# A change to a kernel

A Trainium2 kernel in raw Bass for eight cores. Each change is traced through the code before it is run; then its result is given, and at the end why.

## The inputs

From the reference program:

~~~python
D_MODEL = 1024
BATCH = 4
SEQ = 8192
DEPTH = 1
HEAD_DIM = 64
ATTN_HEADS = 8
KV_HEADS = 2
Q_PER_KV = ATTN_HEADS // KV_HEADS
WINDOW = 128
BLOCK = 128
ATTN_WIDTH = ATTN_HEADS * HEAD_DIM
KV_WIDTH = KV_HEADS * HEAD_DIM
POOL_WINDOWS = (2, 4, 8, 16)
POOL_GROUPS = len(POOL_WINDOWS)
POOL_WIDTH = D_MODEL - ATTN_WIDTH
POOL_GROUP_DIM = POOL_WIDTH // POOL_GROUPS
MIX_WIDTH = ATTN_WIDTH + POOL_WIDTH
IN_WIDTH = ATTN_WIDTH + 2 * KV_WIDTH + POOL_WIDTH
D_FF = ((8 * D_MODEL // 3 + 127) // 128) * 128
N_MOD = 9
ALPHA = (2.0 * DEPTH) ** 0.25
BETA = (8.0 * DEPTH) ** -0.25
LN_EPS = 1e-5
NEG_INF = -1e30
kernel_name = "hybrid_swa_sink_pool_macaron_deepnorm_adaln"
def setup_inputs(seed: int = 0) -> dict:
    key = jax.random.key(seed)
    ks = jax.random.split(key, 24)
    L, D, F = DEPTH, D_MODEL, D_FF
    nrm = lambda k, shape, s: jax.random.normal(k, shape, jnp.float32) * s
    col_scale = jnp.concatenate([
        jnp.ones((ATTN_WIDTH + KV_WIDTH,), jnp.float32),
        jnp.full((KV_WIDTH + POOL_WIDTH,), BETA, jnp.float32)])
    return {
        "x": nrm(ks[0], (BATCH, SEQ, D), 1.0),
        "c": nrm(ks[1], (BATCH, D), 1.0),
        "w_ada": nrm(ks[2], (L, D, N_MOD * D), 0.5 * D ** -0.5),
        "b_ada": nrm(ks[3], (L, N_MOD * D), 0.02),
        "ffn1_w_gate": nrm(ks[4], (L, D, F), D ** -0.5),
        "ffn1_w_up": nrm(ks[5], (L, D, F), BETA * D ** -0.5),
        "ffn1_w_down": nrm(ks[6], (L, F, D), BETA * F ** -0.5),
        "ln1_g": 1.0 + nrm(ks[7], (L, D), 0.02),
        "ln1_b": nrm(ks[8], (L, D), 0.02),
        "w_in": nrm(ks[9], (L, D, IN_WIDTH), D ** -0.5) * col_scale,
        "attn_sinks": nrm(ks[10], (L, ATTN_HEADS), 0.5),
        "pool_w_mix": nrm(ks[11], (L, POOL_GROUPS, POOL_GROUP_DIM, POOL_GROUP_DIM), POOL_GROUP_DIM ** -0.5),
        "pool_scale": 1.0 + nrm(ks[12], (L, POOL_WIDTH), 0.1),
        "w_out": nrm(ks[13], (L, MIX_WIDTH, D), BETA * MIX_WIDTH ** -0.5),
        "ln2_g": 1.0 + nrm(ks[14], (L, D), 0.02),
        "ln2_b": nrm(ks[15], (L, D), 0.02),
        "ffn2_w_gate": nrm(ks[16], (L, D, F), D ** -0.5),
        "ffn2_w_up": nrm(ks[17], (L, D, F), BETA * D ** -0.5),
        "ffn2_w_down": nrm(ks[18], (L, F, D), BETA * F ** -0.5),
        "ln3_g": 1.0 + nrm(ks[19], (L, D), 0.02),
        "ln3_b": nrm(ks[20], (L, D), 0.02),
    }
~~~

## The kernel

This version passes the check below. Parts that the changes do not touch are left out, as marked.

~~~python
import numpy as np
import ml_dtypes
from contextlib import ExitStack
import concourse.bass as bass
import concourse.mybir as mybir
from concourse.bass_utils import run_bass_kernel_spmd
F32 = mybir.dt.float32
BF16 = mybir.dt.bfloat16
ALU = mybir.AluOpType
AF = mybir.ActivationFunctionType
D = 1024
FF = 2816
NFC = 22
SEQ = 8192
NOWN = 32
NBLK = 33
TOK_OWN = 4096
ALPHA = 2.0 ** 0.25
LN_EPS = 1e-5
EPS_POST = LN_EPS / (ALPHA * ALPHA)
POOL_WINDOWS = (2, 4, 8, 16)
PG = 2048
NPAGE = 33
GSC = (0.5 / ALPHA, 1.0 / ALPHA, 0.5 / ALPHA)
TILES0 = [[4 * t + i for i in range(4)] for t in range(6)] + [[24 + 3 * t + i for i in range(3)] for t in range(3)]
TILES1 = [[4 * t + i for i in range(4)] for t in range(8)]
MIX_TILES = [[4 * t + 1 + j for j in range(4)] for t in range(8)]
MODS = range(2, 8)
DOT_FC = (3, 4, 7, 8, 11, 12, 15, 16)
class Tally:
    def __init__(self, nc, es, known):
        self.nc, self.es, self.known = nc, es, known
        self.sem, self.value, self.now = {}, {}, {}
    def named(self, name):
        if name not in self.sem:
            self.sem[name] = self.es.enter_context(self.nc.semaphore("s_" + name))
            self.value[name] = 0
        return self.sem[name]
    def up(self, name, key=None, by=1):
        s = self.named(name)
        self.value[name] += by
        assert (name, key) not in self.now, (name, key)
        self.now[name, key] = self.value[name]
        return s, by
    def at(self, name, key=None):
        s = self.named(name)
        return s, (self.known[name, key] if self.known else 1)
class Banks:
    def __init__(self):
        self.stamp, self.clock, self.taken = [0] * 8, 0, [[] for _ in range(8)]
    def pick(self, n):
        best = None
        for b in range(0, 8, n):
            key = max(self.stamp[b:b + n]) + (4 if n == 1 and self.stamp[b] >= 0 and self.stamp[b ^ 1] >= 0 else 0)
            if min(self.stamp[b:b + n]) >= 0 and (best is None or key < best[0]):
                best = (key, b)
        for i in range(best[1], best[1] + n):
            self.stamp[i] = -1
        return best[1]
    def give(self, b, n, *events):
        self.clock += 1
        for i in range(b, b + n):
            self.stamp[i] = self.clock
            self.taken[i] = list(events)
def gu_page(f, fc):
    return fc if f == 0 else (11 + fc if fc < 8 else 14 + fc if fc < 19 else fc)
def dn_page(f, fc):
    return 22 + fc // 2 if f == 0 else fc // 2
def dn_off(f, fc):
    return (22 * PG if f == 0 else 0) + fc * D
def row_steps(f, t, fc):
    tiles = TILES0 if f == 0 else TILES1
    if t + 1 == len(tiles) or (f == 0 and t == 1):
        return []
    first, step = (10, 3) if (f, t) == (0, 0) else (8, 3) if (f, t) == (1, 0) else (5, 4)
    j, ph = divmod(fc - first, step)
    return [("r%d" % (ph + 1), tiles[t + 1][j])] if fc >= first and ph < 2 and j < len(tiles[t + 1]) else []
# ... lines 78 to 90 left out
def down_steps(f, t, b, h):
    blks = (TILES0 if f == 0 else TILES1)[t]
    if f == 1:
        return ([("p3", blks[b - 1])] if b else []) if h == 0 else [("p1", blks[b]), ("p2", blks[b])]
    if h == 0:
        return [("p3", blks[b - 1]), ("p4", blks[b - 1])] if b else []
    if t == len(TILES0) - 1 and b == len(blks) - 1:
        return [("p5", blks[b - 1]), ("p6", blks[b - 1])]
    return [("p5", blks[b - 1]), ("p1", blks[b]), ("p6", blks[b - 1]), ("p2", blks[b])] if b else [("p1", blks[b]), ("p2", blks[b])]
def seam_steps(n):
    return {0: [("p1", 32), ("p2", 32)], 1: [("p3", 32), ("p4", 32)], 2: [("p5", 32), ("p6", 32)]}.get(n, [])
def row_slot(j):
    return 4 - j % 2
def row_ends(blks):
    return [[b for j, b in enumerate(blks) if j % 2 == i][-1] for i in range(2)]
def stat_slot(f, blk, second):
    if (f, blk) == (0, 32):
        return 6 + second
    k = [b.index(blk) for b in (TILES0 if f == 0 else TILES1) if blk in b][0]
    return 2 * (k % 2) + second
def mix_slot(n):
    return (n + 3) % 5
def e_slot(n):
    return n % 2 + (2 if n < 2 else 0)
def raw_slot(T):
    return min(T, 1) + 2
PLAN = [([("k", 4)], [("q", 0), ("q", 1)]), ([("q", 2), ("q", 3)], []), ([("v", 0)], [("v", 1)]), ([("v", 2)], [("v", 3)])]
CASTS = {n: [("g", (n + 4) % 17)] for n in range(15)}
CASTS.update({20: [("g", 17)], 23: [("g", 2)], 25: [("g", 3)], 24: [("g", 18)], 26: [("g", 21)], 28: [("d", i) for i in range(5)], 30: [("g", 19)],
              31: [("g", 20), ("d", 9), ("d", 10)]})
def build_program():
    known, spot = {}, {}
    build_once(known, spot)
    return build_once(known, spot)
def build_once(known, spot):
    nc = bass.Bass("TRN2", target_bir_lowering=False)
    def din(name, shape, dt=F32):
        return nc.dram_tensor(name, list(shape), dt, kind="ExternalInput").ap()
# ... lines 129 to 133 left out
    wdn_d = [din(f"wdn{f}", [NFC, 128, D]) for f in range(2)]
    lng_d = [din(f"lng{i}", [1, D]) for i in range(3)]
    lnb_d = [din(f"lnb{i}", [1, D]) for i in range(3)]
    w_in_d = din("w_in", [128, 8 * 1280])
    w_out_d = din("w_out", [8, 128, D])
    wmixT_d = din("wmixT", [128, 4 * 128])
    small_d = din("small", [128, 9])
    ident_d = din("ident", [128, 128], BF16)
    masks_d = din("masks", [128, 3 * 128], BF16)
    amat_d = din("amat", [128, 12 * 128], BF16)
    out_c = nc.dram_tensor("out_c", [NOWN, 128, D], F32, kind="ExternalOutput").ap()
    scr_x1 = nc.dram_tensor("scr_x1", [NBLK, 128, D], F32).ap()
    scr_x2 = nc.dram_tensor("scr_x2", [NOWN, 128, D], F32).ap()
    scr_n = [nc.dram_tensor(f"scr_n{i}", [NBLK, 128, D], BF16).ap() for i in range(3)]
    scr_g = [nc.dram_tensor(f"scr_g{i}", [1, D], F32).ap() for i in range(3)]
    with ExitStack() as es:
        tally = Tally(nc, es, known)
        up, at = tally.up, tally.at
        bank = Banks()
        def sb(name, shape, dt=F32):
            return es.enter_context(nc.sbuf_tensor("t_" + name, list(shape), dt))
        W = sb("W", [128, NPAGE * PG], BF16)
# ... lines 156 to 173 left out
        mhalf = sb("mhalf", [128, 1])
        mv = sb("mv", [128, 8, 2])
        rs = sb("rs", [128, 8, 2])
        ps = es.enter_context(nc.psum_tensor("ps", [128, 8, 512], F32))
        aT = aTt[:].rearrange("p (f n) -> p f n", n=512)
        nrow = [nn[:, i * D:(i + 1) * D] for i in range(3)]
        nwide = nn[:, 0:2 * D].bitcast(F32)
        def turned(v):
            return v.rearrange("p (j k n) -> p k j n", j=4, n=32)
        def pair(b):
            return ps[:, b:b + 2, :].rearrange("p a n -> p (a n)")
        def page(p, n=1):
            return W[:, p * PG:(p + n) * PG]
        AO = 5120
        E_v = [v.rearrange("p (j k n) -> p j k n", j=2, k=2)
               for v in [aTt[:, AO + i * 2048:AO + 2048 + i * 2048] for i in range(2)] + [page(17), page(18)]]
        attn_v = [aTt[:, 9216 + i * 512:9728 + i * 512].rearrange("p (c n) -> p c n", n=128) for i in range(2)]
        pool_v = [aTt[:, 10240 + i * 512:10752 + i * 512].rearrange("p (c n) -> p c n", n=128) for i in range(2)]
        vp = W[:, 9 * PG:9 * PG + 6 * 640].rearrange("p (s n) -> p s n", n=640)
        kT = W[:, 19 * PG:19 * PG + 1024].rearrange("p (s n) -> p s n", n=128)
        amat = W[:, 20 * PG:20 * PG + 1536].rearrange("p (s n) -> p s n", n=128)
        masks = W[:, 20 * PG + 1536:20 * PG + 1920].rearrange("p (s n) -> p s n", n=128)
        qT = [page(21).rearrange("p (c n) -> p c n", n=512), nn[:, 0:2 * D].rearrange("p (c n) -> p c n", n=512)]
        win_v = page(0, 5).rearrange("p (k n) -> p k n", n=1280)
        wo_v = page(5, 4).rearrange("p (c n) -> p c n", n=D)
        den = sgt[:].rearrange("p a n -> p (a n)").bitcast(F32)
        x0_v = [aTt[:, 11264 - 2048 * (i + 1):11264 - 2048 * i].bitcast(F32) for i in range(4)]
        n0_v = [nrow[0], nrow[1], nrow[2], aTt[:, 0:D]]
        stage = [page(17 + j).bitcast(F32) for j in range(16)]
        x2_v = [page(p).bitcast(F32) for p in (31, 32)]
        H = [v.rearrange("p (g k n) -> p g k n", k=8, n=32) for v in (hT[:], nrow[2], page(11, 2), page(13, 2))]
        halo = W[:, 19 * PG + 1024:20 * PG].rearrange("p (k n) -> p k n", k=8)
        mixed_v = [v.rearrange("p (k n) -> p k n", k=8) for v in (page(15, 2), page(11, 2), hT[:], aTt[:, 0:4096])]
        def mod_v(T):
            return halo if T < 0 else mixed_v[T if T < 2 else 2 + T % 2]
        gspot = [(lng[:], "lng"), (lnb[:], "lnb"), (gate[:], "gate"), (nwide, "nwide")]
        last0 = len(TILES0) - 1
        def tensor(e):
            def take(n):
                b = bank.pick(n)
                for name, key in bank.taken[b] + (bank.taken[b + 1] if n == 2 and bank.taken[b + 1] != bank.taken[b] else []):
                    e.wait_ge(*at(name, key))
                return b
            def gateup(f, t, fc, T, rows_wait=None):
# ... lines 218 to 228 left out
                else:
                    for gu in range(2):
                        for kc in range(8):
                            o = p * PG + gu * 1024 + kc * 128
                            ins = e.matmul(ps[:, b + gu, 0:T], lhsT=W[:, o:o + 128], rhs=H[0][:, 0:T // 32, kc, :], start=(kc == 0), stop=(kc == 7))
                ins.then_inc(*up("gateup", (f, t, fc)))
                bank.give(b, 2, ("act", (f, t, fc)))
            def down(f, b, h, k, lo, hi):
                for fc in range(lo, hi):
                    o = dn_off(f, fc) + h * 512
                    ins = e.matmul(ps[:, k, :], lhsT=aT[:, fc, b * 128:(b + 1) * 128], rhs=W[:, o:o + 512], start=(fc == 0), stop=(fc == NFC - 1))
                return ins
            def proj_qk(T, c, nb=4):
                b = take(1)
                spot["qk", T, c] = b
                if c == 4 and T < 1:
                    e.wait_ge(*at("w_in"))
                if c == 4:
                    if T > 0:
                        e.wait_ge(*at("h_act", ("mix", T, 7 if T == 1 else 6)))
                        if T > 1:
                            e.wait_ge(*at("h_dve", ("mix", T, 7)))
                    else:
                        e.wait_ge(*(at("h_dve", ("mix", T, 7)) if T < 0 else at("h_act", ("mix", T, 7))))
                n = nb * 128
                for kc in range(8):
                    ins = e.matmul(ps[:, b, 0:n], lhsT=win_v[:, kc, c * 128:(c + 1) * 128], rhs=mod_v(T)[:, kc, :], start=(kc == 0), stop=(kc == 7))
                ins.then_inc(*up("proj", (T, c)))
                bank.give(b, 1, ("qk", (T, c)))
            def proj_v(T, j, blk):
                b = take(2)
                spot["v", blk] = b
                for kc in range(8):
                    for h in range(2):
                        ins = e.matmul(ps[:, b + h, 0:320], lhsT=mod_v(T)[:, kc, j * 128:(j + 1) * 128], rhs=win_v[:, kc, 640 + h * 320:960 + h * 320],
                                       start=(kc == 0), stop=(kc == 7))
                ins.then_inc(*up("values", blk))
                bank.give(b, 2, ("vcopy", blk))
            def scores(n):
# ... lines 268 to 272 left out
                for jj in range(2):
                    sl = (n - 1 + jj) % 8
                    b = take(2)
                    spot["sc", n, jj] = b
                    for kv in range(2):
                        ins = e.matmul(ps[:, b + kv, :].rearrange("p (c q) -> p c q", c=4), lhsT=kT[kv * 64:(kv + 1) * 64, sl, :],
                                       rhs=qT[qb][kv * 64:(kv + 1) * 64, :, (n % 4) * 128:(n % 4 + 1) * 128], start=True, stop=True)
                    ins.then_inc(*up("scores", (n, jj)))
                    bank.give(b, 2, ("exp", (n, jj)))
            def attend(n):
                gb, ie = n + 1, e_slot(n)
                sp_, sc_ = (gb - 1) % 6, gb % 6
                b = take(2)
                spot["at", n] = b
                e.wait_ge(*at("mask", (n, 1)))
                for jj in range(2):
                    for kv in range(2):
                        ins = e.matmul(ps[kv * 64:(kv + 1) * 64, b + 1, :], lhsT=ones[:], rhs=E_v[ie][:, jj, kv, :], start=(jj == 0), stop=(jj == 1))
                ins.then_inc(*up("denom", n))
                e.wait_ge(*at("vcopy", gb))
                for jj, sl in ((0, sp_), (1, sc_)):
                    for kv in range(2):
                        ins = e.matmul(ps[kv * 64:(kv + 1) * 64, b, :], lhsT=vp[:, sl, kv * 64:(kv + 1) * 64], rhs=E_v[ie][:, jj, kv, :],
                                       start=(jj == 0), stop=(jj == 1))
                ins.then_inc(*up("numer", n))
                b2 = take(1)
                spot["pool", n] = b2
                if n == 0:
                    e.wait_ge(*at("mix_ld", "masks"))
                a0 = 8 if n == 0 else 4
                for g in range(4):
                    e.matmul(ps[:, b2, g * 128:(g + 1) * 128], lhsT=vp[:, sp_, 128 + g * 128:256 + g * 128], rhs=amat[:, g, :], start=True, stop=False)
                    ins = e.matmul(ps[:, b2, g * 128:(g + 1) * 128], lhsT=vp[:, sc_, 128 + g * 128:256 + g * 128], rhs=amat[:, a0 + g, :],
                                   start=False, stop=True)
                ins.then_inc(*up("pools", n))
                bank.give(b2, 1, ("pcopy", n))
                bank.give(b, 2, ("attn", n))
            def mix_out(n):
                b = take(2)
                spot["out", n] = b
                e.wait_ge(*at("pcopy", n))
                e.wait_ge(*at("attn", n))
                if n == 0:
                    e.wait_ge(*at("fold", 7))
                for h in range(2):
                    for c in range(8):
                        l = attn_v[n % 2][:, c, :] if c < 4 else pool_v[n % 2][:, c - 4, :]
                        ins = e.matmul(ps[:, b + h, :], lhsT=l, rhs=wo_v[:, c, h * 512:(h + 1) * 512], start=(c == 0), stop=(c == 7))
                ins.then_inc(*up("mixed", n))
                bank.give(b, 2, ("resid", ("mix", n)))
            def fold(c):
                b = take(2)
                spot["fold", c] = b
                if c == 0:
                    e.wait_ge(*at("wmix", 3))
                e.wait_ge(*at(f"xld{c % 3}", ("fold", c)))
                for h in range(2):
                    ins = e.matmul(ps[:, b + h, :], lhsT=xs[3][:, c * 128:(c + 1) * 128], rhs=xs[c % 3][:, h * 512:(h + 1) * 512], start=True, stop=True)
                ins.then_inc(*up("folded", c))
                bank.give(b, 2, ("fold", c))
            def seam(b, h):
                if (b, h) == (0, 0):
                    proj_qk(-1, 4, 1)
                    proj_v(-1, 0, 0)
                    proj_qk(0, 4)
                elif (b, h) == (0, 1):
                    proj_qk(0, 0)
                    proj_qk(0, 1)
                elif (b, h) == (1, 0):
                    proj_qk(0, 2)
                    proj_qk(0, 3)
                    proj_v(0, 0, 1)
                elif (b, h) == (1, 1):
                    scores(0)
                    proj_v(0, 1, 2)
                elif (b, h) == (2, 0):
                    scores(1)
                    proj_v(0, 2, 3)
            e.wait_ge(*at("const", "small"))
            e.wait_ge(*at("rows0", 3))
            for q in range(2):
# ... lines 354 to 356 left out
                for j in range(4):
                    kc = 4 * q + j
                    for i in range(4):
                        ins = e.transpose(out=tv[:, j, i * 128:(i + 1) * 128], in_=n0_v[i][:, kc * 128:(kc + 1) * 128], identity=ident[:])
                ins.then_inc(*up("turned", q))
                bank.give(b, 2, ("h_act", ("ffn", 0, 0, 4 * q + 1)), ("h_dve", ("ffn", 0, 0, 4 * q + 3)))
            for f, tiles in ((0, TILES0), (1, TILES1)):
# ... lines 364 to 431 left out
        def scalar(e):
            def silu(f, t, fc):
                T = len((TILES0 if f == 0 else TILES1)[t]) * 128
                i, b = fc % 2, spot.get(("gu", f, t, fc), 0)
                e.wait_ge(*at("gateup", (f, t, fc)))
                if fc >= 2:
                    e.wait_ge(*at("act", (f, t, fc - 2)))
                elif t:
                    e.wait_ge(*at("act", (f, t - 1, NFC - 2 + fc)))
                e.activation(out=sgt[:, i, 0:T], in_=ps[:, b, 0:T], func=AF.Silu).then_inc(*up("silu", (f, t, fc)))
            def modulate(stage, mi, hb, nb, kcs):
                for kc in kcs:
                    v = H[hb][:, 0:4 * nb, kc, :]
                    e.wait_ge(*at(f"hT{hb}", stage + (3,)))
                    e.activation(out=v, in_=v, func=AF.Identity, scale=msc[:, 3 * mi + 1, kc:kc + 1],
                                 bias=msc[:, 3 * mi, kc:kc + 1]).then_inc(*up("h_act", stage + (kc,)))
            def mix_modulate(T, kcs):
                k = raw_slot(T)
                e.wait_ge(*at(f"hT{k}", ("mix", T, 3)))
                if T == 2:
                    e.wait_ge(*at("gateup", (0, last0, 21)))
                elif T == 3:
                    e.wait_ge(*at("down", (0, last0, 2, 1)))
                elif T > 3:
                    e.wait_ge(*at("values", 4 * T - 4))
                for kc in kcs:
                    e.activation(out=mod_v(T)[:, kc, :].rearrange("p (g n) -> p g n", n=32), in_=H[k][:, :, kc, :], func=AF.Identity,
                                 scale=msc[:, 4, kc:kc + 1], bias=msc[:, 3, kc:kc + 1]).then_inc(*up("h_act", ("mix", T, kc)))
            def store_row(f, blk, k):
                e.wait_ge(*at("flip", ("row", f, blk)))
                e.dma_start(out=scr_n[2 * f][blk], in_=xs[k][:].bitcast(BF16)[:, 0:D]).then_inc(*up(f"rst{k}", (f, blk), 16))
            def sums(i, x, d, tag):
                e.activation(out=d, in_=x, func=AF.Identity, accum_out=ss[:, i, 0:1]).then_inc(*up("s_sum", tag))
                e.wait_ge(*at("s_sum", tag))
                e.activation(out=ss[:, i, 0:1], in_=ss[:, i, 0:1], func=AF.Copy, scale=-1.0 / D).then_inc(*up("s_mean", tag))
                e.wait_ge(*at("s_mean", tag))
                e.activation(out=d, in_=x, func=AF.Square, bias=ss[:, i, 0:1], accum_out=ss[:, i, 1:2]).then_inc(*up("s_sq", tag))
            def normed(i, x, d, tag):
                e.wait_ge(*at("s_root", tag))
                e.activation(out=ss[:, i, 3:4], in_=ss[:, i, 0:1], func=AF.Copy, scale=ss[:, i, 2:3]).then_inc(*up("s_off", tag))
                e.wait_ge(*at("s_off", tag))
                return e.activation(out=d, in_=x, func=AF.Identity, scale=ss[:, i, 2:3], bias=ss[:, i, 3:4])
            def qk(T, c, nb=4):
                b = spot.get(("qk", T, c), 0)
                e.wait_ge(*at("proj", (T, c)))
                if c < 4:
                    if T == 0 and c == 0:
                        e.wait_ge(*at("gateup", (0, last0, 21)))
                    if T == 1 and c == 0:
                        for i in range(2):
                            e.wait_ge(*at(f"nxt{TILES0[last0][i] % 2}", TILES0[last0][i]))
                    e.activation(out=qT[T % 2][:, c, :], in_=ps[:, b, :], func=AF.Copy).then_inc(*up("qk", (T, c)))
                else:
                    s = 7 if T < 0 else 4 * T % 8
                    e.activation(out=kT[:, s:s + nb, :].rearrange("p s n -> p (s n)"), in_=ps[:, b, 0:nb * 128],
                                 func=AF.Copy).then_inc(*up("qk", (T, c)))
            def values(blk):
                b = spot.get(("v", blk), 0)
                e.wait_ge(*at("values", blk))
                e.activation(out=vp[:, blk % 6, :].rearrange("p (a n) -> p a n", n=320), in_=ps[:, b:b + 2, 0:320],
                             func=AF.Copy if blk else AF.Identity, scale=1.0 if blk else small[:, 8:9]).then_inc(*up("vcopy", blk))
            def exps(n):
                for jj in range(2):
                    b = spot.get(("sc", n, jj), 0)
                    e.wait_ge(*at("scores", (n, jj)))
                    if n >= 4:
                        e.wait_ge(*at("numer", n - 2))
                    e.activation(out=E_v[e_slot(n)][:, jj, :, :], in_=ps[:, b:b + 2, :], func=AF.Exp, scale=0.125).then_inc(*up("exp", (n, jj)))
            def attend(n):
                b2 = spot.get(("pool", n), 0)
                e.wait_ge(*at("pools", n))
                if n >= 2:
                    e.wait_ge(*at("mixed", n - 2))
                e.activation(out=pool_v[n % 2].rearrange("p c q -> p (c q)"), in_=ps[:, b2, :], func=AF.Copy).then_inc(*up("pcopy", n))
                e.wait_ge(*at("den", n))
                e.activation(out=den, in_=den, func=AF.Ln).then_inc(*up("logden", n))
                e.wait_ge(*at("logden", n))
                e.activation(out=den, in_=den, func=AF.Exp, scale=-1.0).then_inc(*up("recip", n))
            def mix_scale(n):
                k, s = mix_slot(n), n % 4
                e.wait_ge(*at("centre", ("mix", n)))
                e.wait_ge(*at("root", ("mix", n)))
                e.activation(out=xs[k][:], in_=xs[k][:], func=AF.Copy, scale=rs[:, s, 1:2]).then_inc(*up("scaled", n))
            def seam(b, h):
                if (b, h) == (0, 0):
                    qk(-1, 4, 1)
                    values(0)
                    qk(0, 4)
                elif (b, h) == (0, 1):
                    qk(0, 0)
                    qk(0, 1)
                elif (b, h) == (1, 0):
                    qk(0, 2)
                    qk(0, 3)
                    values(1)
                    mix_modulate(1, range(4))
                elif (b, h) == (1, 1):
                    exps(0)
                    values(2)
                    mix_modulate(1, range(4, 8))
                elif (b, h) == (2, 0):
# ... lines 533 to 536 left out
            e.wait_ge(*at("c_ld"))
            e.activation(out=crow[:], in_=crow[:], func=AF.Silu).then_inc(*up("c_silu"))
            for i in range(4):
                e.wait_ge(*at(f"x0_{i}", "first"))
                sums(i, x0_v[i], n0_v[i], ("first", i))
            for i in range(4):
                normed(i, x0_v[i], n0_v[i], ("first", i)).then_inc(*up("rows0", i))
            e.wait_ge(*at("const", "small"))
            e.activation(out=small[:, 0:4], in_=small[:, 0:4], func=AF.Exp).then_inc(*up("sinkexp"))
            e.wait_ge(*at("modrow", 0))
            e.wait_ge(*at("modrow", 1))
# ... lines 548 to 627 left out
        def vector(e):
            def act(f, t, fc):
                T = len((TILES0 if f == 0 else TILES1)[t]) * 128
                b = spot.get(("gu", f, t, fc), 0)
                e.wait_ge(*at("silu", (f, t, fc)))
                if (f, t) == (0, 1) and fc in (6, 10, 14, 18):
                    e.wait_ge(*at(f"tst{(fc - 6) // 4}"))
                e.tensor_tensor(out=aT[:, fc, 0:T], in0=ps[:, b + 1, 0:T], in1=sgt[:, fc % 2, 0:T], op=ALU.mult).then_inc(*up("act", (f, t, fc)))
            def sums(x, s, tag):
                for h in range(2):
                    ins = e.bn_stats(out=stt[:, s, h, :], in_=x[:, h * 512:(h + 1) * 512])
                ins.then_inc(*up("sums", tag))
            def meanvar(s, eps, tag):
                e.wait_ge(*at("sums", tag))
                e.bn_aggr(out=mv[:, s, :], in_=stt[:, s, :, :].rearrange("p a s -> p (a s)")).then_inc(*up("mean", tag))
                e.wait_ge(*at("mean", tag))
                e.tensor_scalar_add(out=rs[:, s, 0:1], in0=mv[:, s, 1:2], scalar1=eps).then_inc(*up("var", tag))
            def centre(x, s, g, tag):
                e.wait_ge(*at("mean", tag))
                e.scalar_tensor_tensor(out=x, in0=x, scalar=mv[:, s, 0:1], in1=g, op0=ALU.subtract, op1=ALU.mult).then_inc(*up("centre", tag))
            def normalise(x, s, tag):
                if spare:
                    e.wait_ge(*at("flip", spare[-1]))
                e.tensor_scalar(out=nrow[2], in0=x, scalar1=mv[:, s, 0:1], scalar2=rs[:, s, 1:2], op0=ALU.subtract,
                                op1=ALU.mult).then_inc(*up("norm", tag))
            def flip(d, tag):
                e.wait_ge(*(at("norm_s", tag[1]) if tag[0] == "third" else at("norm", tag)))
                e.transpose(out=turned(d), in_=nrow[2].rearrange("p (k j n) -> p k j n", j=4, n=32)).then_inc(*up("flip", tag))
                spare.append(tag)
            spare = []
            def dot(v, j):
                r, kk = divmod(j, 8)
                e.scalar_tensor_tensor(out=v, in0=v, scalar=1.0, in1=crow[:], op0=ALU.mult, op1=ALU.mult,
                                       accum_out=msc[:, r, kk:kk + 1]).then_inc(*up("dot", j))
# ... lines 662 to 677 left out
            def step(f, t, kind, blk):
                if kind in ("r1", "r2"):
                    j = (TILES0 if f == 0 else TILES1)[t + 1].index(blk)
                    k, s, tag = row_slot(j), 4 + j, ("row", f, blk)
                    if kind == "r1":
                        e.wait_ge(*at(f"xld{k}", tag))
                        sums(xs[k][:], s, tag)
                        meanvar(s, LN_EPS, tag)
                    else:
                        e.wait_ge(*at("root", tag))
                        if (f, t, j) == (0, 0, 0):
                            e.wait_ge(*at("turned", 1))
                        normalise(xs[k][:], s, tag)
                        flip(xs[k][:].bitcast(BF16)[:, 0:D], tag)
                    return
                if kind == "held":
                    return
                tiles = TILES0 if f == 0 else TILES1
                k = [b.index(blk) for b in tiles if blk in b][0]
                x = xs[k][:]
                s, tag = stat_slot(f, blk, kind > "p3"), ("post" if kind < "p4" else "next", f, blk)
                if kind == "p1":
                    e.wait_ge(*(at("held", blk) if f == 0 and blk < 4 else at("resid", (f, blk))))
                    sums(x, s, tag)
                elif kind == "p2":
                    meanvar(s, EPS_POST, tag)
                    if blk == 0:
                        e.wait_ge(*at("lng", 0 if f == 0 else 2))
                    centre(x, s, lng[:], tag)
                elif kind == "p3":
                    e.wait_ge(*at("root", tag))
                    e.wait_ge(*at("centre", tag))
                    if blk == 0:
                        e.wait_ge(*at("lnb", 0 if f == 0 else 2))
                    e.scalar_tensor_tensor(out=x, in0=x, scalar=rs[:, s, 1:2], in1=lnb[:], op0=ALU.mult, op1=ALU.add).then_inc(*up("post", (f, blk)))
                elif kind == "p4":
                    e.wait_ge(*at("post", (f, blk)))
                    sums(x, s, tag)
                elif kind == "p5":
                    meanvar(s, LN_EPS, tag)
                else:
                    e.wait_ge(*at("root", tag))
                    if blk == TILES0[last0][0]:
                        e.wait_ge(*at("h_dve", ("mix", -1, 7)))
                    normalise(x, s, tag)
                    if blk == 32:
                        e.wait_ge(*at("xst2", ("x1", 32)))
                        flip(x.bitcast(BF16)[:, 0:D], tag)
                    else:
                        if blk >= 2:
                            e.wait_ge(*at(f"nxt{blk % 2}", blk - 2))
                        flip(nrow[blk % 2], tag)
            def modulate(stage, mi, hb, nb, kcs):
                for kc in kcs:
                    v = H[hb][:, 0:4 * nb, kc, :]
                    e.wait_ge(*at(f"hT{hb}", stage + (3,)))
                    e.tensor_scalar(out=v, in0=v, scalar1=msc[:, 3 * mi + 1, kc:kc + 1], scalar2=msc[:, 3 * mi, kc:kc + 1], op0=ALU.mult,
                                    op1=ALU.add).then_inc(*up("h_dve", stage + (kc,)))
            def mix_modulate(T, kcs):
                k = raw_slot(T)
# ... lines 738 to 746 left out
                for kc in kcs:
                    e.tensor_scalar(out=mod_v(T)[:, kc, :].rearrange("p (g n) -> p g n", n=32), in0=H[k][:, :, kc, :], scalar1=msc[:, 4, kc:kc + 1],
                                    scalar2=msc[:, 3, kc:kc + 1], op0=ALU.mult, op1=ALU.add).then_inc(*up("h_dve", ("mix", T, kc)))
            def mask(n):
                for jj in range(2):
                    if n == 0 and jj == 0:
                        e.wait_ge(*at("mix_ld", "masks"))
                    mi = 0 if jj else (2 if n == 0 else 1)
                    v = E_v[e_slot(n)][:, jj, :, :].rearrange("p k (c q) -> p (k c) q", q=128)
                    e.wait_ge(*at("exp", (n, jj)))
                    e.tensor_tensor(out=v, in0=v, in1=masks[:, mi, :].unsqueeze(1).to_broadcast([128, 8, 128]), op=ALU.mult).then_inc(*up("mask", (n, jj)))
            def denom(n):
                b = spot.get(("at", n), 0)
                e.wait_ge(*at("denom", n))
                if n == 0:
                    e.wait_ge(*at("sinkexp"))
                e.tensor_tensor(out=den.rearrange("p (c q) -> p c q", c=4), in0=ps[:, b + 1, :].rearrange("p (c q) -> p c q", c=4),
                                in1=small[:, 0:4].unsqueeze(2).to_broadcast([128, 4, 128]), op=ALU.add).then_inc(*up("den", n))
            def attn(n):
                b = spot.get(("at", n), 0)
                e.wait_ge(*at("numer", n))
                e.wait_ge(*at("recip", n))
                if n >= 2:
                    e.wait_ge(*at("mixed", n - 2))
                e.tensor_tensor(out=attn_v[n % 2].rearrange("p c q -> p (c q)"), in0=ps[:, b, :], in1=den, op=ALU.mult).then_inc(*up("attn", n))
            def mix_sums(n):
                e.wait_ge(*at("resid", ("mix", n)))
                sums(xs[mix_slot(n)][:], n % 4, ("mix", n))
                meanvar(n % 4, EPS_POST, ("mix", n))
            def mix_centre(n):
                if n == 0:
                    e.wait_ge(*at("c_ln"))
                centre(xs[mix_slot(n)][:], n % 4, crow[:], ("mix", n))
            def mix_resid(n):
                k, b = mix_slot(n), spot.get(("out", n), 0)
                e.wait_ge(*at("mixed", n))
                e.wait_ge(*at(f"xld{k}", ("mix", n)))
                e.tensor_tensor(out=xs[k][:], in0=pair(b), in1=xs[k][:], op=ALU.add).then_inc(*up("resid", ("mix", n)))
            def seam(b, h):
                if (b, h) == (1, 1):
                    mask(0)
                elif (b, h) == (2, 0):
                    mask(1)
# ... lines 790 to 800 left out
            for q in range(2):
# ... lines 802 to 804 left out
                for j in range(2, 4):
                    kc = 4 * q + j
                    e.tensor_scalar(out=H[0][:, :, kc, :], in0=tv[:, j, :].rearrange("p (g n) -> p g n", n=32), scalar1=msc[:, 1, kc:kc + 1], scalar2=msc[:, 0, kc:kc + 1], op0=ALU.mult,
                                    op1=ALU.add).then_inc(*up("h_dve", ("ffn", 0, 0, kc)))
            for f, tiles in ((0, TILES0), (1, TILES1)):
                for t, blks in enumerate(tiles):
# ... lines 811 to 849 left out
                    for b in range(len(blks)):
                        k = spot.get(("dn", f, t, b), 0)
                        for h in range(2):
# ... lines 853 to 857 left out
                            if h == 1:
                                e.wait_ge(*at(f"xld{b}", ("res", f, blks[b])))
                                e.wait_ge(*at("gated", (f, t, b, 1)))
                                e.tensor_tensor(out=xs[b][:], in0=pair(k), in1=xs[b][:], op=ALU.add).then_inc(*up("resid", (f, blks[b])))
                            if f == 0 and t == last0:
                                seam(b, h)
                            for kind, blk in down_steps(f, t, b, h):
                                step(f, t, kind, blk)
                if f == 1:
                    step(1, 7, "p3", 31)
                    break
                denom(0)
                attn(0)
                for n in range(NOWN):
                    t, i = divmod(n, 4)
                    if n:
                        mix_sums(n - 1)
                    if n + 2 < NOWN:
                        mask(n + 2)
                    if t == 7:
                        act(1, 0, 2 * i)
                    if n + 1 < NOWN:
                        if t == 7:
                            e.wait_ge(*at("act", (1, 0, 2 * i)))
                        denom(n + 1)
                    if n:
                        mix_centre(n - 1)
                    if n + 1 < NOWN:
                        attn(n + 1)
                    if t == 7:
                        act(1, 0, 2 * i + 1)
                    mix_resid(n)
                    for kind, blk in seam_steps(n):
                        step(0, last0, kind, blk)
                    if 8 <= n < 24:
                        j, ph = divmod(n - 8, 4)
                        if ph == 2:
                            e.wait_ge(*at(f"x2ld{j % 2}", j))
# ... lines 896 to 907 left out
        def gpsimd(e):
            def cast_gu(f, fc):
                p = gu_page(f, fc)
                e.dma_start(out=page(p), in_=wgu_d[f][fc]).then_inc(*up(f"page{p}", f, 16))
            def cast_dn(f, i):
                p = dn_page(f, 2 * i)
                e.dma_start(out=page(p).rearrange("p (c n) -> p c n", n=D),
                            in_=wdn_d[f][2 * i:2 * i + 2].rearrange("c p n -> p c n")).then_inc(*up(f"page{p}", f, 16))
            def root(s, tag):
                e.wait_ge(*at("var", tag))
                e.tensor_tensor(out=rs[:, s, 1:2], in0=rs[:, s, 0:1], in1=mhalf[:], op=ALU.pow).then_inc(*up("root", tag))
            def first_root(i, tag):
                e.wait_ge(*at("s_sq", tag))
                e.tensor_scalar(out=ss[:, i, 1:2], in0=ss[:, i, 1:2], scalar1=1.0 / D, scalar2=LN_EPS, op0=ALU.mult,
                                op1=ALU.add).then_inc(*up("s_var", tag))
                e.wait_ge(*at("s_var", tag))
                e.tensor_tensor(out=ss[:, i, 2:3], in0=ss[:, i, 1:2], in1=mhalf[:], op=ALU.pow).then_inc(*up("s_root", tag))
            def step(f, t, kind, blk):
                if kind == "r1":
                    root(4 + (TILES0 if f == 0 else TILES1)[t + 1].index(blk), ("row", f, blk))
                if kind == "held":
                    if blk == 0:
                        e.wait_ge(*at("gate", "gate0"))
                    e.wait_ge(*at("raw", blk))
                    e.tensor_tensor(out=xs[blk][:], in0=xs[blk][:], in1=gate[:], op=ALU.mult).then_inc(*up("held_g", blk))
                    e.wait_ge(*(at("xld4", ("held", blk)) if blk else at("nwide", "x")))
                    e.wait_ge(*at("held_g", blk))
                    e.tensor_tensor(out=xs[blk][:], in0=xs[blk][:], in1=xs[4][:] if blk else nwide, op=ALU.add).then_inc(*up("held", blk))
                if kind[0] != "p":
                    return
                k = [b.index(blk) for b in (TILES0 if f == 0 else TILES1) if blk in b][0]
                if kind == "p2":
                    root(stat_slot(f, blk, 0), ("post", f, blk))
                elif kind == "p3":
                    e.wait_ge(*at("post", (f, blk)))
                    e.dma_start(out=scr_x1[blk] if f == 0 else out_c[blk], in_=xs[k][:]).then_inc(*up(f"xst{k}", ("x1" if f == 0 else "out", blk), 16))
                elif kind == "p5":
                    root(stat_slot(f, blk, 1), ("next", f, blk))
                elif kind == "p6":
                    e.wait_ge(*at("flip", ("next", f, blk)))
                    e.dma_start(out=scr_n[1][blk], in_=xs[2][:].bitcast(BF16)[:, 0:D] if blk == 32 else nrow[blk % 2]).then_inc(*up(
                        "nxt_last" if blk == 32 else f"nxt{blk % 2}", blk, 16))
            def mix_finish(n):
                k = mix_slot(n)
                e.wait_ge(*at("scaled", n))
                if n == 0:
                    e.wait_ge(*at("gate", "lnb1"))
                e.tensor_tensor(out=xs[k][:], in0=xs[k][:], in1=gate[:], op=ALU.add).then_inc(*up("shifted", n))
                e.wait_ge(*at("shifted", n))
                e.dma_start(out=scr_x2[n], in_=xs[k][:]).then_inc(*up(f"xst{k}", ("x2", n), 16))
            def cast_mix(n):
                for kind, i in CASTS.get(n, ()):
                    if kind == "d":
                        if i == 0:
                            e.wait_ge(*at("values", 32))
                        if i == 9:
                            e.wait_ge(*at("pools", 31))
                        cast_dn(1, i)
                        continue
# ... lines 967 to 973 left out
                    elif i in (6, 7):
                        e.wait_ge(*at("numer", i - 6))
                    elif i == 8:
                        e.wait_ge(*at("down", (0, last0, 2, 1)))
                    elif i in (17, 18):
                        e.wait_ge(*at(f"r2st{i - 17}", i - 15))
                    elif i == 19:
                        e.wait_ge(*at("scores", (31, 1)))
                    elif i == 20:
                        e.wait_ge(*at("pools", 31))
                        e.wait_ge(*at("mask", (31, 1)))
                    elif i == 21:
                        e.wait_ge(*at("scores", (27, 1)))
                    cast_gu(1, i)
            e.wait_ge(*at("consts"))
            for i in range(4):
                first_root(i, ("first", i))
            e.wait_ge(*at("ada12"))
            for fc in range(NFC):
# ... lines 993 to 1038 left out
            def load_h(stage, a, blks, hb):
                n = len(blks)
                s = scr_n[a][blks[0]:blks[0] + n].rearrange("b (i a) c -> a (b i) c", i=4)
                for j in range(4):
                    e.dma_start(out=H[hb][32 * j:32 * j + 32, 0:4 * n].rearrange("p g k n -> p g (k n)"),
                                in_=s[:, :, 256 * j:256 * j + 256]).then_inc(*up(f"hT{hb}", stage + (j,), 16))
            def row_load(f, t, j):
                blk = (TILES0 if f == 0 else TILES1)[t + 1][j]
                k = row_slot(j)
                e.dma_start(out=xs[k][:], in_=x_c[blk] if f == 0 else scr_x2[blk]).then_inc(*up(f"xld{k}", ("row", f, blk), 16))
            def left(f, blk):
                k = [b.index(blk) for b in (TILES0 if f == 0 else TILES1) if blk in b][0]
                e.wait_ge(*at(f"xst{k}", ("x1" if f == 0 else "out", blk)))
                if blk == 32:
                    e.wait_ge(*at("nxt_last", 32))
                elif f == 0:
                    e.wait_ge(*at("norm", ("next", 0, blk)))
            def res_load(f, b, blk):
                e.dma_start(out=xs[b][:], in_=x_c[blk] if f == 0 else scr_x2[blk]).then_inc(*up(f"xld{b}", ("res", f, blk), 16))
            def ada_load(t, j):
                a = 8 * (t + 1) + j
                e.dma_start(out=xs[j % 3][:], in_=adaT[a]).then_inc(*up(f"xld{j % 3}", ("ada", a), 16))
            def gate_out(i):
                to = scr_g[i].rearrange("o (k q j) -> (o k) q j", q=4, j=32)
                e.wait_ge(*at("gturned", i))
                for q in range(4):
                    e.dma_start(out=to[:, q, :], in_=gsT[32 * q:32 * q + 8, :]).then_inc(*up("scg", (i, q), 16))
# ... lines 1066 to 1181 left out
            def mix_load(n):
                k = mix_slot(n)
                if n >= 5:
                    e.wait_ge(*at(f"xst{k}", ("x2", n - 5)))
                elif n >= 2:
                    left(0, TILES0[last0][n - 2])
                else:
                    e.wait_ge(*at("fold", 3 if n == 0 else 7))
                e.dma_start(out=xs[k][:], in_=scr_x1[n + 1]).then_inc(*up(f"xld{k}", ("mix", n), 16))
# ... lines 1191 to 1261 left out
_NC_CACHE = {}
# ... lines 1263 to 1267 left out
    gen = np.zeros((2, 4, 128, 128), np.float32)
    first = np.zeros((4, 128, 128), np.float32)
# ... lines 1270 to 1282 left out
def kernel(x, c, w_ada, b_ada, ffn1_w_gate, ffn1_w_up, ffn1_w_down, ln1_g, ln1_b,
# ... lines 1284 to 1290 left out
    bf = ml_dtypes.bfloat16
    cur, prev, gen, first = _consts()
    def gu(wg, wu):
        a = np.stack([f32(wg[0]), f32(wu[0])]).reshape(2, 8, 128, NFC, 128)
        return np.ascontiguousarray(a.transpose(3, 2, 0, 1, 4)).reshape(NFC, 128, PG)
# ... lines 1296 to 1319 left out
    for core in range(8):
        b, half = core // 2, core % 2
        own = x[b, half * TOK_OWN:(half + 1) * TOK_OWN]
        halo = x[b, TOK_OWN - 128:TOK_OWN] if half == 1 else x[b, 0:128]
        m = dict(shared)
        m["x_c"] = np.concatenate([halo, own], axis=0).reshape(NBLK, 128, D)
        m["c_row"] = c[b:b + 1]
        sm = small.copy()
        sm[:, 8] = float(half)
        m["small"] = sm
        m["masks"] = np.concatenate([cur, prev, prev * half], axis=1).astype(bf)
        am = np.concatenate([gen[0], gen[1], gen[1] if half else first], axis=0)
        m["amat"] = np.ascontiguousarray(am.transpose(1, 0, 2)).reshape(128, 12 * 128).astype(bf)
        in_maps.append(m)
    res = run_bass_kernel_spmd(nc, in_maps, core_ids=list(range(8)))
    out = np.empty((4, SEQ, D), np.float32)
    for core in range(8):
        b, half = core // 2, core % 2
        out[b, half * TOK_OWN:(half + 1) * TOK_OWN] = np.asarray(res.results[core]["out_c"], dtype=np.float32).reshape(TOK_OWN, D)
    return out
~~~

## The check

Each version is built for the chip and then run in the instruction-level simulator with its race detector on. The run must end, and the outputs must be finite and agree with the reference within bounds. A version can fail by a data race, a semaphore race, a deadlock, NaN or inf, wrong values, a read of memory that it has not written, or a refusal by the build. The simulator fills memory that was never written with NaN and refuses most reads of bytes that still belong to an earlier tile.

## Change 1, to the kernel above

~~~diff
--- before.py
+++ after.py
@@ -140,7 +140,7 @@
     small_d = din("small", [128, 9])
     ident_d = din("ident", [128, 128], BF16)
     masks_d = din("masks", [128, 3 * 128], BF16)
-    amat_d = din("amat", [128, 12 * 128], BF16)
+    amat_d = din("amat", [128, 8 * 144], BF16)
     out_c = nc.dram_tensor("out_c", [NOWN, 128, D], F32, kind="ExternalOutput").ap()
     scr_x1 = nc.dram_tensor("scr_x1", [NBLK, 128, D], F32).ap()
     scr_x2 = nc.dram_tensor("scr_x2", [NOWN, 128, D], F32).ap()
@@ -180,6 +180,8 @@
         nwide = nn[:, 0:2 * D].bitcast(F32)
         def turned(v):
             return v.rearrange("p (j k n) -> p k j n", j=4, n=32)
+        def pooled(b):
+            return ps[:, b:b + 2, 0:288].rearrange("p a (c q) -> p a c q", c=2)
         def pair(b):
             return ps[:, b:b + 2, :].rearrange("p a n -> p (a n)")
         def page(p, n=1):
@@ -191,7 +193,8 @@
         pool_v = [aTt[:, 10240 + i * 512:10752 + i * 512].rearrange("p (c n) -> p c n", n=128) for i in range(2)]
         vp = W[:, 9 * PG:9 * PG + 6 * 640].rearrange("p (s n) -> p s n", n=640)
         kT = W[:, 19 * PG:19 * PG + 1024].rearrange("p (s n) -> p s n", n=128)
-        amat = W[:, 20 * PG:20 * PG + 1536].rearrange("p (s n) -> p s n", n=128)
+        amat = W[:, 20 * PG:20 * PG + 1152].rearrange("p (s n) -> p s n", n=144)
+        tail_v = [W[:, 20 * PG + 1152 + i * 128:20 * PG + 1280 + i * 128].bitcast(F32) for i in range(2)]
         masks = W[:, 20 * PG + 1536:20 * PG + 1920].rearrange("p (s n) -> p s n", n=128)
         qT = [page(21).rearrange("p (c n) -> p c n", n=512), nn[:, 0:2 * D].rearrange("p (c n) -> p c n", n=512)]
         win_v = page(0, 5).rearrange("p (k n) -> p k n", n=1280)
@@ -279,6 +282,18 @@
                                        rhs=qT[qb][kv * 64:(kv + 1) * 64, :, (n % 4) * 128:(n % 4 + 1) * 128], start=True, stop=True)
                     ins.then_inc(*up("scores", (n, jj)))
                     bank.give(b, 2, ("exp", (n, jj)))
+            def pools(n):
+                b2 = take(2)
+                spot["pool", n] = b2
+                if n < 0:
+                    e.wait_ge(*at("mix_ld", "masks"))
+                    e.wait_ge(*at("vcopy", 0))
+                for g in range(4):
+                    lo = 128 if n < 0 else 0
+                    ins = e.matmul(ps[:, b2 + g // 2, g % 2 * 144 + lo:g % 2 * 144 + 144], lhsT=vp[:, (n + 1) % 6, 128 + g * 128:256 + g * 128],
+                                   rhs=amat[:, g + (4 if n == 0 else 0), lo:144], start=True, stop=True)
+                ins.then_inc(*up("pools", n))
+                bank.give(b2, 2, ("ptail", n), ("tcopy", n)) if n >= 0 else bank.give(b2, 2, ("tcopy", n))
             def attend(n):
                 gb, ie = n + 1, e_slot(n)
                 sp_, sc_ = (gb - 1) % 6, gb % 6
@@ -295,22 +310,13 @@
                         ins = e.matmul(ps[kv * 64:(kv + 1) * 64, b, :], lhsT=vp[:, sl, kv * 64:(kv + 1) * 64], rhs=E_v[ie][:, jj, kv, :],
                                        start=(jj == 0), stop=(jj == 1))
                 ins.then_inc(*up("numer", n))
-                b2 = take(1)
-                spot["pool", n] = b2
-                if n == 0:
-                    e.wait_ge(*at("mix_ld", "masks"))
-                a0 = 8 if n == 0 else 4
-                for g in range(4):
-                    e.matmul(ps[:, b2, g * 128:(g + 1) * 128], lhsT=vp[:, sp_, 128 + g * 128:256 + g * 128], rhs=amat[:, g, :], start=True, stop=False)
-                    ins = e.matmul(ps[:, b2, g * 128:(g + 1) * 128], lhsT=vp[:, sc_, 128 + g * 128:256 + g * 128], rhs=amat[:, a0 + g, :],
-                                   start=False, stop=True)
-                ins.then_inc(*up("pools", n))
-                bank.give(b2, 1, ("pcopy", n))
+                pools(n)
                 bank.give(b, 2, ("attn", n))
             def mix_out(n):
                 b = take(2)
                 spot["out", n] = b
                 e.wait_ge(*at("pcopy", n))
+                e.wait_ge(*at("ptail", n))
                 e.wait_ge(*at("attn", n))
                 if n == 0:
                     e.wait_ge(*at("fold", 7))
@@ -338,6 +344,7 @@
                 elif (b, h) == (0, 1):
                     proj_qk(0, 0)
                     proj_qk(0, 1)
+                    pools(-1)
                 elif (b, h) == (1, 0):
                     proj_qk(0, 2)
                     proj_qk(0, 3)
@@ -497,12 +504,21 @@
                     if n >= 4:
                         e.wait_ge(*at("numer", n - 2))
                     e.activation(out=E_v[e_slot(n)][:, jj, :, :], in_=ps[:, b:b + 2, :], func=AF.Exp, scale=0.125).then_inc(*up("exp", (n, jj)))
+            def tails(n):
+                b2 = spot.get(("pool", n), 0)
+                e.wait_ge(*at("pools", n))
+                if n >= 1:
+                    e.wait_ge(*at("ptail", n - 1))
+                e.activation(out=tail_v[n % 2].rearrange("p (a c q) -> p a c q", a=2, c=2), in_=pooled(b2)[:, :, :, 128:144],
+                             func=AF.Copy).then_inc(*up("tcopy", n))
             def attend(n):
                 b2 = spot.get(("pool", n), 0)
                 e.wait_ge(*at("pools", n))
                 if n >= 2:
                     e.wait_ge(*at("mixed", n - 2))
-                e.activation(out=pool_v[n % 2].rearrange("p c q -> p (c q)"), in_=ps[:, b2, :], func=AF.Copy).then_inc(*up("pcopy", n))
+                e.activation(out=pool_v[n % 2].rearrange("p (a c) q -> p a c q", a=2)[:, :, :, 16:128], in_=pooled(b2)[:, :, :, 16:128],
+                             func=AF.Copy).then_inc(*up("pcopy", n))
+                tails(n)
                 e.wait_ge(*at("den", n))
                 e.activation(out=den, in_=den, func=AF.Ln).then_inc(*up("logden", n))
                 e.wait_ge(*at("logden", n))
@@ -520,6 +536,7 @@
                 elif (b, h) == (0, 1):
                     qk(0, 0)
                     qk(0, 1)
+                    tails(-1)
                 elif (b, h) == (1, 0):
                     qk(0, 2)
                     qk(0, 3)
@@ -769,6 +786,13 @@
                 if n >= 2:
                     e.wait_ge(*at("mixed", n - 2))
                 e.tensor_tensor(out=attn_v[n % 2].rearrange("p c q -> p (c q)"), in0=ps[:, b, :], in1=den, op=ALU.mult).then_inc(*up("attn", n))
+            def ptail(n):
+                b2 = spot.get(("pool", n), 0)
+                e.wait_ge(*at("tcopy", n))
+                if n >= 2:
+                    e.wait_ge(*at("mixed", n - 2))
+                e.tensor_tensor(out=pool_v[n % 2].rearrange("p (a c) q -> p a c q", a=2)[:, :, :, 0:16], in0=pooled(b2)[:, :, :, 0:16],
+                                in1=tail_v[(n - 1) % 2].rearrange("p (a c q) -> p a c q", a=2, c=2), op=ALU.add).then_inc(*up("ptail", n))
             def mix_sums(n):
                 e.wait_ge(*at("resid", ("mix", n)))
                 sums(xs[mix_slot(n)][:], n % 4, ("mix", n))
@@ -867,6 +891,7 @@
                     step(1, 7, "p3", 31)
                     break
                 denom(0)
+                ptail(0)
                 attn(0)
                 for n in range(NOWN):
                     t, i = divmod(n, 4)
@@ -883,6 +908,7 @@
                     if n:
                         mix_centre(n - 1)
                     if n + 1 < NOWN:
+                        ptail(n + 1)
                         attn(n + 1)
                     if t == 7:
                         act(1, 0, 2 * i + 1)
@@ -980,7 +1006,7 @@
                     elif i == 19:
                         e.wait_ge(*at("scores", (31, 1)))
                     elif i == 20:
-                        e.wait_ge(*at("pools", 31))
+                        e.wait_ge(*at("ptail", 31))
                         e.wait_ge(*at("mask", (31, 1)))
                     elif i == 21:
                         e.wait_ge(*at("scores", (27, 1)))
@@ -1328,8 +1354,9 @@
         sm[:, 8] = float(half)
         m["small"] = sm
         m["masks"] = np.concatenate([cur, prev, prev * half], axis=1).astype(bf)
-        am = np.concatenate([gen[0], gen[1], gen[1] if half else first], axis=0)
-        m["amat"] = np.ascontiguousarray(am.transpose(1, 0, 2)).reshape(128, 12 * 128).astype(bf)
+        after = gen[0][:, :, 0:16]
+        am = np.concatenate([np.concatenate([gen[1], after], axis=2), np.concatenate([gen[1] if half else first, after], axis=2)], axis=0)
+        m["amat"] = np.ascontiguousarray(am.transpose(1, 0, 2)).reshape(128, 8 * 144).astype(bf)
         in_maps.append(m)
     res = run_bass_kernel_spmd(nc, in_maps, core_ids=list(range(8)))
     out = np.empty((4, SEQ, D), np.float32)
~~~

### Trace

1. Hunks in order.
- `amat_d` goes from 1536 to 1152 columns.
- `pooled(b)` views two PSUM banks, columns 0:288, as a=2, c=2, q=144.
- `amat` becomes 8 slices of 144. `tail_v` is two fp32 views of page 20.
- PE gains `pools(n)` with `take(2)`, replacing the one-bank pair of accumulating matmuls. `mix_out` gains a `ptail` wait, and the PE seam (0,1) gains `pools(-1)`.
- ACT gains `tails(n)`, a narrower `pcopy`, and `tails(-1)` in seam (0,1).
- DVE gains `ptail(n)` before each `attn(n)`.
- The page 20 cast now waits on `ptail` 31.
- The host builds `amat` as [128, 8*144].
- The new semaphores are `tcopy` and `ptail`.

2. Does the arithmetic still give the pool? Before, `vp[sp_]` was multiplied by `gen[0]` (slices 0 to 3) and `vp[sc_]` by `gen[1]`, or by `first`/`gen[1]` at n = 0. Now block n+1 is multiplied by [gen[1] | gen[0][:, :, 0:16]], and columns 128:144 are that block's contribution to the first 16 tokens of the next block. The largest entry of `POOL_WINDOWS` is 16, so a trailing window touches the previous block only for q = 0..14, and 16 columns are enough. `_consts` is partly left out, so the zeros of `gen[0]` beyond column 15 rest on that window. At n = 0 the index is g+4, the second group, which uses `first` when half is 0. Block 0's values are scaled by `small[:, 8:9]` = half, so the incoming tail is zero on the first half, as before. Host shapes: (4,128,144) twice gives (8,128,144), transposed to (128,8,144), which is 1152 columns.

3. PSUM columns. g = 0..3 write bank b2 + g//2 at 0:144 and 144:288, 1152 bytes of a 2048-byte bank, so no output crosses a bank. Each group is one matmul with `start=True, stop=True`. The Trainium skill (PSUM) says such a start clears the bank's bits and leaves the data, so g = 1 does not damage g = 0, and nothing accumulates later. For n = -1, lo = 128: columns 128:144 and 272:288 are written. `tails(-1)` reads `[:, :, :, 128:144]`, which is exactly 128:144 and 144+128 = 272:288. No unwritten column is read there; for n >= 0 all 288 columns are written.

4. Bytes of page 20. `amat` occupies 0:1152, `tail_v[0]` 1152:1280, `tail_v[1]` 1280:1408, and masks start at 1536. Each tail is 128 bf16 = 64 fp32 = 2*2*16, which matches the rearrange, and the start is 4-byte aligned. The page's previous owner is the first feed-forward's fc 20. `tails(-1)` writes after `pools(-1)`, which waits `mix_ld` "masks" and follows those matmuls on PE. The load of `amat` lies in left-out lines; it cannot be confirmed that it names `amat` rather than a fixed width.

5. Tail slot rotation.
- n = -1 writes slot 1.
- `ptail(0)` reads `tail_v[(0-1) % 2]` = slot 1 after `tcopy` 0 (count 2, so the count for -1 is included).
- `tails(0)` writes slot 0, its first use.
- `tails(1)` writes slot 1 after `at("ptail", 0)`, its reader.
- n = 16 writes slot 0 after `ptail` 15, which read slot 0 holding tail 14.
- n = 31 writes slot 1 after `ptail` 30.

No overwrite precedes its read.

6. Bank release. For n >= 0 `bank.give` lists `ptail` and `tcopy` but not `pcopy`. Is the `pcopy` read unprotected? `pcopy(n)` comes directly before `tcopy(n)` on ACT, whose queue is strict FIFO by the Trainium skill, and the `ptail` wait follows both. The next owner waits for both listed events. For n = -1 there is no `pcopy` or `ptail`, and `tcopy` alone is given. Could DVE's `ptail` collide with ACT in the same banks? `e.wait_ge(*at("tcopy", n))` precedes it, so ACT's reads are done; PE is kept out by the give.

7. `pool_v`. ACT writes 16:128 and DVE writes 0:16. Both wait `mixed` n-2, and `mix_out` waits `pcopy` and `ptail`. For n = 0 the region overlaps aT chunks 20 and 21, but both writes follow `pools(0)`, which is after the last down projections on PE. Complete coverage holds before the matmul reads it.

8. vp. `pools(n)` reads only slot (n+1) % 6. `at("vcopy", gb)` in `attend` precedes it, and `pools(-1)` waits `vcopy` 0. The removed `mix_ld` wait at n = 0 is carried by `pools(-1)`, earlier on PE.

9. Deadlock around the new waits. ACT `attend(n+1)` issues `pcopy`, then `tails`, which waits `ptail(n)`. On DVE `ptail(n)` follows `denom(n)` and `mix_centre(n-2)`. ACT's previous `attend(n)` already waited `den` n, and `mix_centre` needs only earlier statistics and, once, `c_ln`. `ptail(n)` itself needs `tcopy` n, earlier on ACT, and `mixed` n-2, which the following `attn(n)` needs as well. No cycle closes. At the start, DVE runs `denom(0)`, `ptail(0)`, `attn(0)`, while ACT does `tcopy` 0 before waiting for `den` 0.

10. Does `take(2)` in `pools` starve or tie a knot? `attend` holds one pair, so three remain; `give` follows issue at once elsewhere in the printed PE code. With the printed takes, the oldest pair at `pools(n+1)` holds something like `mix_out(n-1)` or the older scores; `resid` n-1 is on DVE before `ptail(n+1)`. A wait on `act` (1,0,2i+1), which DVE runs after `ptail(n+1)`, would need the newest pair chosen, against the stamp order. The full PE interleave is left out.

11. `pools(-1)` waits `mix_ld` "masks" at PE seam (0,1), earlier than before. DVE needs it by seam (1,1). The queue position of the load is left out, so a cycle through it is neither shown nor excluded.

12. Release of page 20: `at("ptail", 31)` implies `tcopy` 31 and `pools` 31, covering the readers and writers of `amat` and both tails; `mask` (31,1) covers the masks.

13. Operands. `ptail` has one PSUM input and one fp32 SBUF input, as VectorE allows. Patterns have three free dimensions: strides 512, 144, 1 in PSUM and 256, 128, 1 in `pool_v`. ACT and DVE may read PSUM; the matmul moves 144 columns.

14. Nothing printed fails. The riskiest new access is the reuse of `tail_v` between ACT and DVE, closed by `e.wait_ge(*at("ptail", n - 1))`. What remains open is the early `mix_ld` wait and the unseen load. The forecast is a pass.

Verdict before the run: it passes the check (chance of passing: 82 in 100).

### Result

The version passed the check. It also gave the right result on a Trainium2 chip.

## Why change 1 passed

A near version failed with a data race:

~~~text
RaceCondition: Single-core race (core 0)
WRITE(t_W) without proper synchronization with prior op READ(t_W) which is DVE instruction #1345, but this WRITE is only synchronized with DVE instructions through #1344. The current op is SDMA packets on SWDGE queue 0 (qPoolDynamic) engines 0,1,2,3,4,5,6,7,8,9,10,11,12,13,14,15 (#160 on engine 0).
Prior Instruction I-17108 : DVE TensorTensor out=[dt.bfloat16@t_aT_set+10752:[[11264, 128], [128, 4], [1, 16]]] in=[dt.float32@ps_set+1024:[[4096, 128], [512, 2], [144, 2], [1, 16]], dt.float32@t_W_set+21056:[[33792, 128], [1, 64]]] op=AluOpType.add  update:S[s_ptail]++1
[cut]
~~~

From that version to this one:

~~~diff
--- before.py
+++ after.py
@@ -1007,5 +1007,5 @@
                         e.wait_ge(*at("scores", (31, 1)))
                     elif i == 20:
-                        e.wait_ge(*at("pools", 31))
+                        e.wait_ge(*at("ptail", 31))
                         e.wait_ge(*at("mask", (31, 1)))
                     elif i == 21:
~~~

The weakest place is the end of page 20's life. The change puts `tail_v` there, next to `amat`, so the page, whose masks DVE already reads in `mask`, gains a later DVE reader and an ACT writer. `CASTS` at 31 then refills it: `gu_page(1, 20)` is 20.

Pool waits for `e.wait_ge(*at("ptail", 31))`. `ptail(31)` waits `tcopy` 31, and `tails(31)` waits `pools` 31, so this one wait covers the PE reads of `amat`, the last ACT write of a tail and the last DVE read. `mask` (31,1) covers the masks.

The near version waits `pools` 31 there, which orders PE's reads, and `mask` (31,1), which orders DVE only as far as the last mask; `ptail(31)` comes after that mask on DVE. Its message names a DVE add and the SWDGE write. The add reads `t_W` at fp32 21056, which is bf16 42112 = 20 * 2048 + 1152, the start of `tail_v[0]`. It writes `t_aT` at 10752, the start of `pool_v[1]`, and increments `s_ptail`. An odd n reads `tail_v[0]`. Every odd n up to 29 precedes `mask(31)` on DVE and so is covered by the `mask` (31,1) wait, so this is `ptail(31)`, and the write is `cast_gu(1, 20)`, the only printed cast that refills page 20 for the second feed-forward. Order known through #1344 is likely `centre` of mix 29, the DVE instruction just before it, reached through `scaled` 29.

Whether ACT's `tails(31)` write is unordered there too is not shown: it turns on where `mix_scale(29)`, which raises `scaled` 29, stands on ACT, in left-out lines.

The rule, from message and code: a refill must wait for the last access to the page by every engine that uses it; an earlier access by the same engine, as `mask` (31,1) is for DVE, is not enough.

The trace in hindsight. Step 12 decided it: `ptail` 31 implies `tcopy` 31 and `pools` 31. The near version shows what its absence costs, though step 14 ranked the reuse of `tail_v` between ACT and DVE as riskier.

Step 7 is false in "For n = 0 the region overlaps aT chunks 20 and 21": n = 0 uses `pool_v[0]`, 10240:10752, which is chunk 20 alone; chunk 21 is `pool_v[1]`. The verdict is unaffected.

Steps 4, 10 and 11 rested on left-out lines, and step 10's "something like" was a guess. The pass settles for the simulator, and the chip run agrees, that the unseen `amat` load works, that the earlier `mix_ld` wait closes no cycle, and that `take(2)` does not stall.

To carry over. When a change parks new data in a page that is later refilled by DMA, list every engine that now reads or writes that page and check that the refill waits for the last access of each, not only for the readers it waited for before.
